# A change to a kernel

A Trainium2 kernel in Tile for eight cores. Each change is traced through the code before it is run; then its result is given, and at the end why.

## The inputs

From the reference program:

~~~python
D_MODEL = 2048
BATCH = 1
SEQ = 256
DEPTH = 2
N_MIXERS = 2
N_CONV_LAYERS = (DEPTH + 1) // 2
N_RWKV_LAYERS = DEPTH // 2
CONV_WIDTH = 3
HEAD_SIZE = 64
N_HEADS = D_MODEL // HEAD_SIZE
D_DECAY_LORA = 96
D_AAA_LORA = 96
D_GATE_LORA = 256
D_FF = 5632
RMS_EPS = 1e-6
GN_EPS = 64e-5
L2_EPS = 1e-12
kernel_name = "hybrid_shortconv_rwkv7_convffn"
_first_inputs = setup_float32
_narrow_inputs = setup_float32
~~~

The reference program's inputs, by name, type and shape, before any split over the cores:

~~~text
x: bfloat16 [1, 256, 2048]
norm_g: bfloat16 [2, 4, 2048]
sc_w_in: bfloat16 [1, 2048, 6144]
sc_conv: bfloat16 [1, 3, 2048]
sc_w_out: bfloat16 [1, 2048, 2048]
rw_mu: bfloat16 [1, 6, 2048]
rw_wr: bfloat16 [1, 2048, 2048]
rw_wk: bfloat16 [1, 2048, 2048]
rw_wv: bfloat16 [1, 2048, 2048]
rw_wo: bfloat16 [1, 2048, 2048]
rw_w0: bfloat16 [1, 2048]
rw_w1: bfloat16 [1, 2048, 96]
rw_w2: bfloat16 [1, 96, 2048]
rw_a0: bfloat16 [1, 2048]
rw_a1: bfloat16 [1, 2048, 96]
rw_a2: bfloat16 [1, 96, 2048]
rw_g1: bfloat16 [1, 2048, 256]
rw_g2: bfloat16 [1, 256, 2048]
rw_kk: bfloat16 [1, 2048]
rw_ka: bfloat16 [1, 2048]
rw_rk: bfloat16 [1, 32, 64]
rw_gn_g: bfloat16 [1, 2048]
rw_gn_b: bfloat16 [1, 2048]
ffn_w_up: bfloat16 [2, 2048, 11264]
ffn_conv: bfloat16 [2, 3, 11264]
ffn_conv_b: bfloat16 [2, 11264]
ffn_w_down: bfloat16 [2, 5632, 2048]
~~~

## The kernel

This version passes the check below. Parts that the changes do not touch are left out, as marked.

~~~python
from concourse import mybir
import concourse.bass as bass
ALU = mybir.AluOpType
AF = mybir.ActivationFunctionType
BF = mybir.dt.bfloat16
F32 = mybir.dt.float32
I32 = mybir.dt.int32
AXX = mybir.AxisListType.X
G = [list(range(8))]
AX = ("core_a", "core_b", "hbm")
D = 2048
KD = 16
FL = 704
DEC = -0.6065306597126334
def input_shard_spec():
    v = (None, AX)
    col = (None, None, AX)
    row = (None, AX, None)
    return {
        "sc_conv": col, "sc_w_out": row,
        "rw_wr": col, "rw_wk": col, "rw_wv": col, "rw_wo": row,
        "rw_w0": v, "rw_w2": col, "rw_a0": v, "rw_a2": col, "rw_g2": col,
        "rw_kk": v, "rw_ka": v, "rw_rk": row, "rw_gn_g": v, "rw_gn_b": v,
        "ffn_w_down": row,
    }
class Plan:
    def __init__(self):
        self.clk, self.ready, self.used, self.last = {}, {}, {}, {}
        self.dma, self.xch = 4.4, 0.0
        self.bulk = [False, False]
        self.cols = {}
    @staticmethod
    def key(ap):
        return getattr(getattr(ap, "tensor", None), "name", None)
    def start(self, op):
        t = self.clk.get(op.eng, 0.0)
        for k in op.reads:
            e, te = self.ready.get(k, (None, 0.0))
            t = max(t, te + (0.06 if e != op.eng else 0.0))
        return max(t, self.used.get(op.out, 0.0))
    def commit(self, op):
# ... lines 42 to 54 left out
    def __init__(self, plan, eng, fn, a, k, out, reads, cost, lat):
        self.plan, self.eng, self.fn, self.a, self.k = plan, eng, fn, a, k
        self.out, self.reads, self.cost, self.lat = out, reads, cost, lat
    def emit(self):
        self.fn(*self.a, **self.k)
        self.plan.commit(self)
def is_ap(x):
    return hasattr(x, "tensor") and hasattr(x, "ap")
def free_size(ap):
    n = 1
    for d in list(ap.shape)[1:]:
        n *= d
    return n
class Eng:
    def __init__(self, plan, eng, name, lazy):
        self._p, self._e, self._n, self._lazy = plan, eng, name, lazy
    def __getattr__(self, f):
# ... lines 72 to 74 left out
        def call(*a, **k):
            out = k["out"] if "out" in k else a[0]
            reads = [x for x in [*a, *k.values()] if is_ap(x) and x is not out]
            n = free_size(out)
            if f == "tensor_reduce":
# ... lines 80 to 86 left out
            elif self._n == "DVE":
                fast = 1.0
                if all(x.dtype == BF and self._p.key(x)[:3] not in ("mm_", "ax_") for x in [out, *reads]):
                    fast = {"tensor_tensor": 2.0, "tensor_copy": 4.0, "tensor_scalar": 4.0, "memset": 4.0}.get(f, 1.0)
                c, l = 0.07 + n / 960.0 / fast, 0.08
            else:
                c, l = 0.1 + n / 500.0, 0.1
            op = Op(self._p, self._n, fn, a, k, self._p.key(out), [self._p.key(x) for x in reads], c, l)
# ... lines 95 to 98 left out
def kernel(tc, ins, outs):
    nc = tc.nc
    plan = Plan()
    engs = ((nc.vector, "DVE"), (nc.scalar, "ACT"), (nc.gpsimd, "POOL"), (nc.tensor, "PE"))
    V, S, P, T = (Eng(plan, e, n, False) for e, n in engs)
    v, s_, p_, t_ = (Eng(plan, e, n, True) for e, n in engs)
    out = outs[0]
    pid = nc.sync.partition_id()
    from contextlib import ExitStack
    ET = mybir.EngineType
    with ExitStack() as es:
        const = es.enter_context(tc.sbuf_pool(name="const", bufs=1))
        wts = es.enter_context(tc.sbuf_pool(name="wts", bufs=1))
        acts = es.enter_context(tc.sbuf_pool(name="acts", bufs=1))
        ex = es.enter_context(tc.sbuf_pool(name="ex", bufs=2))
        wk = es.enter_context(tc.sbuf_pool(name="wk", bufs=2))
        sm = es.enter_context(tc.sbuf_pool(name="sm", bufs=2))
        dr = es.enter_context(tc.tile_pool(name="dr", bufs=1, space=bass.MemoryType.DRAM))
        pps = es.enter_context(tc.psum_pool(name="pps", bufs=2))
        rings = {}
        def ring(pool, name, dt, n):
            t = pool.tile([128, 512 if dt == F32 else 1024], dt, name=name)
            q = rings.setdefault(name, [])
            k = plan.key(t[:])
            if len(q) >= n:
                plan.used[k] = plan.last.get(q[-n], 0.0) + 0.06
            q.append(k)
            return t
        def bank(h, dt=F32):
            return ring(pps, f"mm_{h}", dt, 2)
        def abank(dt=F32, h=0):
            return ring(pps, f"ax_{h}", dt, 2)
        ident = const.tile([128, 128], BF, name="ident")
        V.memset(ident[:], 1.0)
        P.affine_select(out=ident[:], in_=ident[:], pattern=[[-1, 128]], compare_op=ALU.is_equal, fill=0.0,
                        base=0, channel_multiplier=1)
        slots = {}
        def wtile(shape, dt, tag, name):
            t = wts.tile(shape, dt, tag=tag, name=name)
            k = plan.key(t[:])
            if tag in slots:
                plan.used[k] = plan.last.get(slots[tag], 0.0)
            slots[tag] = k
            return t
        early = wtile([128, 6, D], BF, "wD", "early")
        xtok = []
        for h in range(2):
# ... lines 146 to 148 left out
        vrs = ex.tile([128, 6, 128], BF, tag="mix3", bufs=2, name="vrs")
# ... lines 150 to 156 left out
        def wdma(dst, src, paced=True):
            i = nc.sync.dma_start(out=dst, in_=src)
            n = 2 * free_size(dst) * 128 / 330e3
            k = plan.key(dst)
            plan.dma = max(plan.dma, plan.used.get(k, 0.0)) + n
            plan.ready[k] = ("DMA", plan.dma + 2.0)
            if paced and len(chain) >= 3:
                tc.add_manual_dep(i.ins, chain[-3].name,
                                  mybir.DependencyInfo(mybir.DependencyClass.Sync, mybir.DependencyReason.DATA),
                                  reason="pace")
            chain.append(i.ins)
        def kp(ap):
            return ap.rearrange("(k p) c -> p k c", p=128)
        xpad = dr.tile([8, D], BF, name="xpad")
        zrow = ex.tile([1, D], BF, tag="big", bufs=5, name="zrow")
# ... lines 172 to 175 left out
        P.dma_start(out=xpad[1:8, :], in_=ins["x"][0, 15:127:16, :])
        for n, nm in enumerate(("rw_w0", "rw_a0", "rw_kk", "rw_ka", "rw_gn_g", "rw_gn_b")):
            P.dma_start(out=vr3[6 + 2 * n:8 + 2 * n, :], in_=ins[nm].rearrange("a (m c) -> (a m) c", c=128))
        P.dma_start(out=vr3[18:20, :], in_=ins["rw_rk"][0].rearrange("(m q) c -> m (q c)", q=2))
        vr2 = vrs[:96, 1, :]
        for g, (j0, n) in enumerate(((1, 1), (4, 2), (2, 1), (0, 1), (3, 1))):
            r0 = (0, 1, 3, 4, 5)[g] * 16
            P.dma_start(out=vr2[r0:r0 + 16 * n, :], in_=ins["rw_mu"][0, j0:j0 + n].rearrange("j (k c) -> (j k) c", c=128))
# ... lines 184 to 191 left out
        for h in range(2):
            x17 = ex.tile([32, D], BF, tag="big", bufs=5, name="x17")
            x17s.append(x17)
            if h == 0:
                nc.sync.dma_start(out=x17[0:1, :], in_=xpad[bass.ds(pid, 1), :])
                nc.sync.dma_start(out=x17[1:17, :], in_=ins["x"][0, bass.ds(pid * 16, 16), :])
            else:
                nc.sync.dma_start(out=x17[0:17, :], in_=ins["x"][0, bass.ds(pid * 16 + 127, 17), :])
        fc = ins["ffn_conv"].rearrange("l t c -> (l t) c")
# ... lines 201 to 210 left out
        def load_up(l):
            w = wtile([128, KD, 2 * FL + 64], BF, "wup", "wup")
            for gu in range(2):
                for q in range(8):
                    o = (FL + 64) * gu
                    wdma(w[:, 2 * q:2 * q + 2, o:o + FL],
                         kp(ins["ffn_w_up"][l, 256 * q:256 * q + 256, bass.ds(pid * FL + 5632 * gu, FL)]))
                    if l == 0 and small:
                        small.pop(0)()
            return w
        def mid_up(w):
            V.tensor_copy(w[:, :, FL:FL + 64], w[:, :, 2 * FL:2 * FL + 64])
            return w
        def load_down(l, name):
            w = wtile([128, 6, D], BF, "wD", name)
            for q in range(5):
                wdma(w[:, q, :], ins["ffn_w_down"][l, 128 * q:128 * q + 128, :])
            V.memset(w[64:128, 5, :], 0.0)
            wdma(w[:64, 5, :], ins["ffn_w_down"][l, 640:704, :])
            return w
        ones_m = const.tile([128, 128], BF, name="ones_m")
        V.memset(ones_m[:], 1.0 / D)
        identf = const.tile([128, 128], F32, name="identf")
        V.tensor_copy(identf[:], ident[:])
        def blkmask(name, b):
            m = const.tile([128, 128], BF, name=name)
            P.memset(m[:], 1.0)
            n = 128 // b
            v = m[:].rearrange("p (n b) -> p n b", b=b)
            P.affine_select(out=v, in_=v, pattern=[[-b, n], [0, b]], compare_op=ALU.is_ge, fill=0.0,
                            base=0, channel_multiplier=1)
            P.affine_select(out=v, in_=v, pattern=[[b, n], [0, b]], compare_op=ALU.is_ge, fill=0.0,
                            base=b - 1, channel_multiplier=-1)
            return m
# ... lines 245 to 247 left out
        nup = const.tile([128, 128], BF, name="nup")
# ... lines 249 to 251 left out
        nlo = const.tile([128, 128], BF, name="nlo")
# ... lines 253 to 255 left out
        iup = const.tile([128, 128], BF, name="iup")
# ... lines 257 to 259 left out
        m_dT = const.tile([128, 128], BF, name="m_dT")
        P.tensor_tensor(out=m_dT[:], in0=nup[:], in1=b8[:], op=ALU.mult)
        m_d = const.tile([128, 128], BF, name="m_d")
        P.tensor_tensor(out=m_d[:], in0=nlo[:], in1=b8[:], op=ALU.mult)
        m_l3 = const.tile([128, 128], BF, name="m_l3")
        P.tensor_tensor(out=m_l3[:], in0=nlo[:], in1=b32[:], op=ALU.mult)
        m_l2 = const.tile([128, 128], BF, name="m_l2")
        P.tensor_tensor(out=m_l2[:], in0=m_l3[:], in1=m_d[:], op=ALU.subtract)
        P.tensor_tensor(out=m_l3[:], in0=nlo[:], in1=m_l3[:], op=ALU.subtract)
        hind = const.tile([128, 2], BF, name="hind")
        V.tensor_copy(hind[:], b64[:, 0:128:64])
        def bc4(m):
            return m[:].unsqueeze(1).to_broadcast([128, 4, 128])
        def vec_T(rows, n, name):
            ps = abank(BF)
            T.transpose(ps[:, :n], rows[:n, :], ident[:n, :n])
            t = const.tile([128, n], F32, name=name)
            V.tensor_copy(t[:], ps[:, :n])
            return t
        RS = 0.375
        def rsqrt_g(src, pp, n, eps, op=ALU.add, pre=None):
            x = sm.tile([128, n], F32, name="nx")
            if pre is not None:
                yield v.tensor_scalar(out=x[:pp], in0=src, scalar1=pre, scalar2=eps, op0=ALU.mult, op1=op)
            else:
                yield v.tensor_scalar(out=x[:pp], in0=src, scalar1=eps, scalar2=None, op0=op)
            t = sm.tile([128, n], I32, name="nt")
            yield v.tensor_scalar(out=t[:pp], in0=x[:pp].bitcast(I32), scalar1=1, scalar2=None, op0=ALU.logical_shift_right)
            y = sm.tile([128, n], F32, name="ny")
            yield v.tensor_scalar(out=y[:pp].bitcast(I32), in0=t[:pp], scalar1=-1.0, scalar2=float(0x5f3759df),
                            op0=ALU.mult, op1=ALU.add)
            a = sm.tile([128, n], F32, name="na")
# ... lines 292 to 294 left out
            c = sm.tile([128, n], F32, name="nb")
            yield v.scalar_tensor_tensor(out=c[:pp], in0=b[:pp], scalar=-10.0 / 3, in1=b[:pp], op0=ALU.add, op1=ALU.mult)
            y2 = sm.tile([128, n], F32, name="ny2")
            yield v.scalar_tensor_tensor(out=y2[:pp], in0=c[:pp], scalar=5.0, in1=y[:pp], op0=ALU.add, op1=ALU.mult)
            return y2
        def now(g):
            try:
                while True:
                    next(g).emit()
            except StopIteration as e:
                return e.value
        def rsqrt(*a, **k):
            return now(rsqrt_g(*a, **k))
        ng = vec_T(vr1, 128, "ng")
        V.tensor_scalar(out=ng[:], in0=ng[:], scalar1=RS, scalar2=None, op0=ALU.mult)
        def gvec(l, j):
            return ng[:, (l * 4 + j) * 16:(l * 4 + j) * 16 + 16]
        xT0 = []
        for h in range(2):
            junk = early[:, 4 + h, :]
            ss = sm.tile([128, 1], F32, name="ss0")
            S.activation(out=junk, in_=xtok[h], func=AF.Square, accum_out=ss[:])
            r = rsqrt(ss[:], 128, 1, 1e-6, pre=1.0 / D)
            xn = junk
            V.tensor_scalar(out=xn, in0=xtok[h], scalar1=r[:], scalar2=None, op0=ALU.mult)
            xt = early[:, h, :].rearrange("p (k t) -> p k t", t=128)
            for q in range(2):
                ps = abank(BF)
                pv = ps[:].rearrange("p (k t) -> p k t", t=128)
                for k in range(8):
                    T.transpose(pv[:, k, :], xn[:, (8 * q + k) * 128:(8 * q + k + 1) * 128], ident[:])
                V.tensor_tensor(out=xt[:, 8 * q:8 * q + 8, :], in0=pv,
                                in1=gvec(0, 0)[:, 8 * q:8 * q + 8].unsqueeze(2).to_broadcast([128, 8, 128]),
                                op=ALU.mult)
            xT0.append(xt)
        cv = const.tile([128, 32], F32, name="cv")
        cvh = const.tile([128, 8], F32, name="cvh")
        ka1 = const.tile([128, 2], F32, name="ka1")
        def make_cv():
            ps = abank(BF)
            T.transpose(ps[:, :32], vr3[:], ident[:32, :32])
            V.tensor_copy(cv[:], ps[:, :32])
            V.tensor_scalar(out=cv[:, 14:16], in0=cv[:, 14:16], scalar1=RS, scalar2=None, op0=ALU.mult)
            V.tensor_scalar(out=cvh[:], in0=cv[:, 6:14], scalar1=0.5, scalar2=None, op0=ALU.mult)
            V.tensor_scalar(out=ka1[:], in0=cvh[:, 6:8], scalar1=-1.0, scalar2=1.0, op0=ALU.mult, op1=ALU.add)
        def make_fv():
            fv = vec_T(vr4, 96, "fv")
            V.tensor_scalar(out=fv[:, 48:96], in0=fv[:, 48:96], scalar1=0.5, scalar2=None, op0=ALU.mult)
            for c0, cn in ((30, 6), (46, 2)):
                V.tensor_scalar(out=fv[64:128, c0:c0 + cn], in0=fv[64:128, c0:c0 + cn], scalar1=0.5, scalar2=None, op0=ALU.mult)
            W["fv"] = fv
        def fcol(l, gu, tap, i):
            c = 48 * gu + ((l * 3 + tap) * 5 + i if i < 5 else 30 + l * 3 + tap)
            return W["fv"][:, c:c + 1]
        def fbias(l, gu, i):
            c = 48 * gu + (36 + l * 5 + i if i < 5 else 46 + l)
            return W["fv"][:, c:c + 1]
        Wup0 = load_up(0)
        xres = []
        def make_xres():
            for h in range(2):
                x17 = x17s[h]
                ps = abank(BF)
                pv = ps[:, :288].rearrange("p (k t) -> p k t", t=18)
                for k in range(KD):
                    T.transpose(pv[:, k, 0:17], x17[:17, 128 * k:128 * k + 128], ident[:17, :17])
                xr = acts.tile([128, KD, 17], F32, name=f"xres{h}")
                V.tensor_copy(xr[:], pv[:, :, 0:17])
                xres.append(xr)
        side = [[], [], [], []]
        added, done = [0] * 4, [0] * 4
        def later(h, g):
            side[h].append(g)
            added[h] += 1
        def after(h, g):
            later(2 + h, g)
        def sider(h):
            while True:
                yield lambda: bool(side[h])
                yield from side[h].pop(0)
                done[h] += 1
        def settled(h, left=0):
            return lambda: added[h] - done[h] <= left
        def coll(h, sends):
            with tc.collective(replica_groups=G, shared_outs=[d[:] for d, _, _, _ in sends], sems=len(sends),
                               stream=f"s{h}") as cc:
                for (d, s, kind, pat), sem in zip(sends, cc.sems):
                    inc = cc.remote_dma_broadcast_einops(d[:], s[:], remote_sem=sem, **{kind: pat})
                    cc.wait_inc(sem, inc, acquire=[d[:]])
                    t = max(plan.ready.get(plan.key(s[:]), (0, 0.0))[1], plan.xch) + 0.5
                    plan.xch = t + free_size(d[:]) * 2 * 128 * 8 / 8 / 350e3
                    if plan.dma > t:
                        plan.xch += 1.8
                        plan.dma += 1.5
                    plan.ready[plan.key(d[:])] = ("X", plan.xch + 0.6)
        def make_mu():
            ps = abank(BF)
            T.transpose(ps[:, :96], vr2[:], ident[:96, :96])
            mu = const.tile([128, 2, 48], BF, name="mu")
            V.tensor_copy(mu[:].rearrange("p a b -> p (a b)"), ps[:, :96])
            W["mu"] = mu
        def out_proj(h, lhs, rhs, nk, halo, hook=None, lat=4.0):
            n, w = (129, 17) if halo else (128, 16)
            src = ex.tile([128, 8, KD, w], BF, name="a2s")
            def evac(mp, pv):
                a = pv.ap
                win = bass.AP(pv.tensor, pv.offset, [a[0], a[1], (16, 8), (1, w)])
                dst = src[:, :, 2 * mp:2 * mp + 2, :].rearrange("p s m t -> p m s t")
                if mp % 2:
                    yield s_.copy(dst, win)
                else:
                    yield v.tensor_copy(dst, win)
            for mp in range(8):
                yield settled(h, 1)
                ps = bank(h)
                pv = ps[:, :2 * n].rearrange("p (m t) -> p m t", t=n)
                for j in range(2):
                    m = 2 * mp + j
                    for k in range(nk):
                        yield t_.matmul(pv[:, j, :], lhsT=lhs(k, m), rhs=rhs(k), start=(k == 0), stop=(k == nk - 1))
                later(h, evac(mp, pv))
            yield settled(h)
            plan.bulk[h] = False
            rcv = ex.tile([128, 8, KD * w], BF, tag="big", bufs=5, name="a2r")
            coll(h, [(rcv, src[:].rearrange("p s m t -> p s (m t)"), "rearrange", "R p S f -> S p R f")])
            if hook:
                hook()
            ps = abank(h=h)
            for r in range(8):
                yield t_.matmul(ps[:, :KD * w], lhsT=ident[:], rhs=rcv[:, r, :], start=(r == 0), stop=(r == 7))
            return ps[:, :KD * w].rearrange("p (k t) -> p k t", t=w), w
        def stat(hp, w):
            sq = wk.tile([128, KD, 17], BF, name="sq", bufs=1)
            yield s_.activation(out=sq[:, :, :w], in_=hp, func=AF.Square)
            st = abank(h=h)
            for k in range(KD):
                yield t_.matmul(st[:, :w], lhsT=ones_m[:], rhs=sq[:, k, :w], start=(k == 0), stop=(k == KD - 1))
            return (yield from rsqrt_g(st[:, :w], 128, w, 1e-6))
        def kb(g, w):
            return g.unsqueeze(2).to_broadcast([128, KD, w])
        def tb(g, w):
            return g.unsqueeze(1).to_broadcast([128, KD, w])
        def post(h, hp, w, g1, g2):
            xr = xres[h][:, :, 17 - w:17]
            hg = wk.tile([128, KD, 17], F32, tag="f1k", bufs=4, name="hg")[:, :, :w]
            yield v.tensor_tensor(out=hg, in0=hp, in1=kb(g1, w), op=ALU.mult)
            r1 = yield from stat(hp, w)
            yield v.tensor_tensor(out=hg, in0=hg, in1=tb(r1[:, :w], w), op=ALU.mult)
            yield v.tensor_tensor(out=xr, in0=xr, in1=hg, op=ALU.add)
            if g2 is None:
                return None
            xg = wk.tile([128, KD, 17], F32, tag="f1k", bufs=4, name="xg")[:, :, :w]
            yield v.tensor_tensor(out=xg, in0=xr, in1=kb(g2, w), op=ALU.mult)
            r2 = yield from stat(xr, w)
            ln = ex.tile([128, KD, 17], BF, name="ln")[:, :, :w]
            yield v.tensor_tensor(out=ln, in0=xg, in1=tb(r2[:, :w], w), op=ALU.mult)
            return ln
        def gather(h, ln, w):
            s = ex.tile([128, KD, 16], BF, name="ags")
            yield v.tensor_copy(s[:], ln[:, :, w - 16:w])
            d = ex.tile([128, 8, KD, 16], BF, tag="big", bufs=5, name="agd")
            coll(h, [(d[:].rearrange("p r k t -> p r (k t)"), s[:].rearrange("p k t -> p (k t)"), "repeat", "R p f -> S p R f")])
            return d
        ch = acts.tile([128, 2, 258], BF, tag="hp0", name="ch")
        V.memset(ch[:, :, 0:2], 0.0)
        gb = acts.tile([128, 2, 258], BF, tag="hp1", name="gb")
        V.memset(gb[:, :, 0:1], 0.0)
        def mixer0(h):
            t0 = 128 * h
            hold = {}
            def evac(j, pv):
                if j == 1:
                    cs = hold["c"] = wk.tile([128, 2, 128], F32, tag="f1k", bufs=4, name="cs")
                    yield s_.copy(cs[:], pv)
                    return
                if j == 2:
# ... lines 471 to 474 left out
                    for m in range(2):
                        t1 = hold[m] = wk.tile([128, 128], F32, tag="u", bufs=6, name="ct")
# ... lines 477 to 485 left out
            for j in (1, 2, 0):
                yield settled(h, 1)
                ps = bank(h)
                pv = ps[:, :256].rearrange("p (m t) -> p m t", t=128)
                for m in range(2):
                    c = 256 * j + 128 * m
                    for k in range(KD):
                        yield t_.matmul(pv[:, m, :], lhsT=Win[:, k, c:c + 128], rhs=xT0[h][:, k, :],
                                        start=(k == 0), stop=(k == KD - 1))
                later(h, evac(j, pv))
            yield settled(h)
            return (yield from out_proj(h, lambda k, m: Wout[:, k, 128 * m:128 * m + 128], lambda k: gb[:, k, t0:t0 + 129], 2, True,
                                        (lambda: (make_cv(), make_fv(), make_mu(), make_xres())) if h == 0 else load_l0))
        def ffn(l, h, Wup, mid, Wd, xT, zc, act, halo, after_up=None):
            t0 = 128 * h
            ao = 1 if halo else 2
            def evac(i, pv, ng_):
                z = wk.tile([128, 2, 130], BF, name="z", bufs=3)
                zz = z[:, :ng_]
                yield s_.copy(zz[:, :, 2:130], pv[:, :ng_])
                yield p_.tensor_copy(zz[:, :, 0:2], zc[:, i, :ng_])
                yield p_.tensor_copy(zc[:, i, :ng_], zz[:, :, 128:130])
                u = []
                for gu in range(ng_):
                    t1 = wk.tile([128, 128], F32, tag="u", bufs=6, name=f"u{gu}")
                    yield s_.activation(out=t1[:], in_=pv[:, gu, :], func=AF.Identity, bias=fbias(l, gu, i), scale=fcol(l, gu, 2, i))
                    u.append(t1)
                after(h, arith(i, z, u, ng_))
            def arith(i, z, u, ng_):
# ... lines 515 to 520 left out
                if i == 5:
                    p = 64
                    u1 = wk.tile([128, 128], F32, tag="u", bufs=6, name="u1")
                    yield s_.copy(u1[:64], u[0][64:128])
                    u.append(u1)
                th = wk.tile([128, 128], F32, tag="u", bufs=6, name="th")
                yield s_.activation(out=th[:p], in_=u[0][:p], func=AF.Tanh, scale=0.5)
                yield v.scalar_tensor_tensor(out=th[:p], in0=th[:p], scalar=1.0, in1=u[0][:p], op0=ALU.add, op1=ALU.mult)
                yield v.tensor_tensor(out=act[:p, i, ao + t0:ao + 128 + t0], in0=th[:p], in1=u[1][:p], op=ALU.mult)
            plan.bulk[h] = True
            for i in range(6):
# ... lines 532 to 534 left out
                yield settled(2 + h, 1)
                ps = bank(h)
                pv = ps[:, :256].rearrange("p (m t) -> p m t", t=128)
                ng_ = 2 if i < 5 else 1
                for gu in range(ng_):
                    c = (FL + 64) * gu + 128 * i
                    for k in range(KD):
                        yield t_.matmul(pv[:, gu, :], lhsT=Wup[:, k, c:c + 128], rhs=xT[:, :, k, :],
                                        start=(k == 0), stop=(k == KD - 1))
                later(h, evac(i, pv, ng_))
# ... lines 545 to 549 left out
            def lhs(k, m):
                return Wd[:, k, 128 * m:128 * m + 128]
            def rhs(k):
                return act[:, k, t0:t0 + 129] if halo else act[:, k, t0 + 2:t0 + 130]
            return (yield from out_proj(h, lhs, rhs, 6, halo))
        def zbuf():
            zc = acts.tile([128, 6, 2, 2], BF, name="zc")
            V.memset(zc[:], 0.0)
            a = acts.tile([128, 6, 260], BF, name="act")
            V.memset(a[:, :, 0:1], 0.0)
            V.memset(a[64:128, 5, :], 0.0)
            return zc, a
        def mixes(h, ln):
            xx = ex.tile([128, 256], BF, tag="mix", bufs=2, name="xx")
            x3 = xx[:].rearrange("p (k t) -> p k t", t=16)
            yield v.tensor_tensor(out=x3, in0=ln[:, :, 0:16], in1=ln[:, :, 1:17], op=ALU.subtract)
            def mix(g, name):
                o = ex.tile([128, 3 * KD, 16], BF, tag="mix3", bufs=2, name=name)
                o4 = o[:].rearrange("p (a k) t -> p a k t", a=3)
                yield v.tensor_tensor(out=o4, in0=x3.unsqueeze(1).to_broadcast([128, 3, KD, 16]),
                                      in1=W["mu"][:, g].rearrange("p (a k) -> p a k", a=3).unsqueeze(3).to_broadcast([128, 3, KD, 16]), op=ALU.mult)
                yield v.tensor_tensor(out=o4, in0=o4, in1=ln[:, :, 1:17].unsqueeze(1).to_broadcast([128, 3, KD, 16]), op=ALU.add)
                return [o[:, 16 * a:16 * a + 16] for a in range(3)]
            mw, ma, mg = yield from mix(0, "mwag")
            ps = abank(h=h)
            for j, (src, c, n) in enumerate(((mw, 0, 96), (ma, 96, 96), (mg, 192, 128), (mg, 320, 128))):
                for k in range(KD):
                    yield t_.matmul(ps[:n, 16 * j:16 * j + 16], lhsT=W["W1"][:, k, c:c + n], rhs=src[:, k, :], start=(k == 0), stop=(k == KD - 1))
            hs = ex.tile([128, 4, 16], BF, name="hs")
            pv = ps[:, :64].rearrange("p (j t) -> p j t", t=16)
            yield v.memset(hs[96:128, 0:2, :], 0.0)
            yield s_.activation(out=hs[:96, 0, :], in_=pv[:96, 0, :], func=AF.Tanh)
            yield s_.copy(hs[:96, 1, :], pv[:96, 1, :])
            gt = wk.tile([128, 2, 16], F32, name="gt")
            yield s_.activation(out=gt[:], in_=pv[:, 2:4, :], func=AF.Tanh, scale=0.5)
            yield v.tensor_scalar(out=hs[:, 2:4, :], in0=gt[:], scalar1=0.5, scalar2=0.5, op0=ALU.mult, op1=ALU.add)
            mk, mr, mv = yield from mix(1, "mkrv")
            res = []
            sends = []
            for s, nm in ((hs[:], "hd"), (mk, "kd"), (mr, "rd"), (mv, "vd")):
                f = 64 if nm == "hd" else 256
                d = ex.tile([128, 8, f // 16, 16], BF, tag=("hd" if nm == "hd" else "big"), bufs=(2 if nm == "hd" else 5), name=nm)
                sends.append((d[:].rearrange("p r k t -> p r (k t)"), s.rearrange("p k t -> p (k t)"), "repeat", "R p f -> S p R f"))
# ... lines 593 to 597 left out
        def make_hpad():
            for h in range(2):
                hpad.append([])
                for n, nm in enumerate(("atp", "rtp")):
                    t = acts.tile([128, 2, 2, 128], BF, tag=f"hp{2 * h + n}", name=f"{nm}{h}")
                    for e in range(2):
                        P.memset(t[64 - 64 * e:128 - 64 * e, e], 0.0)
                    hpad[h].append(t)
        def rwkv(h, hd, kd, rd, vd):
            def proj(w, d, ms=(0, 1), pv=None):
                if pv is None:
                    pv = bank(h)[:, :256].rearrange("p (m t) -> p m t", t=128)
                for m in ms:
                    for k in range(KD):
                        yield t_.matmul(pv[:, m, :], lhsT=w[:, k, 128 * m:128 * m + 128], rhs=d[:, :, k, :], start=(k == 0), stop=(k == KD - 1))
                return pv
            def lora2(parts):
                ps = bank(h)
                pv = ps[:, :256].rearrange("p (m t) -> p m t", t=128)
                for m in range(2):
                    for n, (w, p, j) in enumerate(parts):
                        yield t_.matmul(pv[:, m, :], lhsT=w[:p, 128 * m:128 * m + 128], rhs=hd[:p, :, j, :], start=(n == 0), stop=(n == len(parts) - 1))
                return pv
            def t2(name, dt=BF, n=128):
                if dt == F32:
                    return wk.tile([128, 2, n], dt, tag="f1k", bufs=4, name=name)
                return wk.tile([128, 2, n], dt, name=name, bufs=(2 if name in ("bt", "kt", "gs", "bv", "vT") else 1))
            wps = yield from lora2([(W2w, 96, 0)])
            tw = t2("tw", F32)
            for m in range(2):
                yield s_.activation(out=tw[:, m, :], in_=wps[:, m, :], func=AF.Tanh, bias=cvh[:, 0 + m:1 + m], scale=0.5)
            ld = t2("ld", F32)
            yield v.tensor_scalar(out=ld[:], in0=tw[:], scalar1=0.5 * DEC, scalar2=0.5 * DEC, op0=ALU.mult, op1=ALU.add)
# ... lines 631 to 634 left out
            ncm = sm.tile([128, 2], F32, name="ncm")
            yield v.tensor_scalar(out=ncm[:].unsqueeze(2), in0=cl[:, :, 64:65], scalar1=-1.0, scalar2=None, op0=ALU.mult)
            ep, en = t2(f"ep{h}", BF, 129), t2("en", BF, 129)
            for m in range(2):
                yield s_.activation(out=ep[:, m, :], in_=cl[:, m, :], func=AF.Exp, bias=ncm[:, m:m + 1])
                yield s_.activation(out=en[:, m, :], in_=cl[:, m, :], func=AF.Exp, bias=cl[:, m, 64:65], scale=-1.0)
            aps = yield from lora2([(W2a, 96, 1)])
            ta = t2("ta", F32)
            for m in range(2):
                yield s_.activation(out=ta[:, m, :], in_=aps[:, m, :], func=AF.Tanh, bias=cvh[:, 2 + m:3 + m], scale=0.5)
            av = t2("av")
            yield v.tensor_scalar(out=av[:], in0=ta[:], scalar1=0.5, scalar2=0.5, op0=ALU.mult, op1=ALU.add)
# ... lines 647 to 650 left out
            gs = t2("gs")
            later(h, iter([s_.copy(gs[:], gps)]))
            yield settled(h)
            kps = yield from proj(W["krv"][:, 0], kd)
            ku, sq = t2("ku"), t2("ksq")
            for m in range(2):
                yield s_.activation(out=sq[:, m, :], in_=kps[:, m, :], func=AF.Square, scale=cv[:, 10 + m:11 + m])
                yield v.tensor_scalar(out=ku[:, m, :], in0=kps[:, m, :], scalar1=cv[:, 10 + m:11 + m], scalar2=None, op0=ALU.mult)
            k2 = t2("k2")
            yield v.tensor_tensor(out=k2[:], in0=kps, in1=kf[:], op=ALU.mult)
            rps = yield from proj(W["krv"][:, 1], rd, (0,))
            sps = abank(h=h)
            for m in range(2):
                yield t_.matmul(sps[:, 2 * m:2 * m + 2], lhsT=sq[:, m, :], rhs=hind[:], start=True, stop=True)
            yield from proj(W["krv"][:, 1], rd, (1,), rps)
            vps = yield from proj(W["krv"][:, 2], vd)
            vT = t2("vT")
            yield s_.copy(vT[:], vps)
            rn = yield from rsqrt_g(sps[:, 0:4], 128, 4, 1e-24, op=ALU.max)
            rb = wk.tile([128, 4, 64], F32, tag="f1k", bufs=4, name="rb")
            yield v.tensor_scalar(out=rb[:], in0=rn[:, :4].unsqueeze(2).to_broadcast([128, 4, 64]), scalar1=RS, scalar2=None, op0=ALU.mult)
            nps = abank(h=h)
            npv = nps[:, :256].rearrange("p (m t) -> p m t", t=128)
            for m in range(2):
                yield t_.matmul(npv[:, m, :], lhsT=rb[:, 2 * m:2 * m + 2, :].rearrange("p a b -> p (a b)"), rhs=identf[:], start=True, stop=True)
            kn = t2("kn")
            yield v.tensor_tensor(out=kn[:], in0=ku[:], in1=npv, op=ALU.mult)
            bt, kt = t2("bt"), t2("kt")
            atp, rtp = hpad[h]
            for e in range(2):
                b = 64 * e
                yield v.tensor_tensor(out=atp[b:b + 64, e], in0=kn[b:b + 64], in1=ep[b:b + 64, :, 0:128], op=ALU.mult)
            ba = t2("ba")
            yield v.tensor_tensor(out=ba[:], in0=kn[:], in1=av[:], op=ALU.mult)
            yield v.tensor_tensor(out=bt[:], in0=ba[:], in1=en[:, :, 1:129], op=ALU.mult)
            yield v.tensor_tensor(out=kt[:], in0=k2[:], in1=en[:, :, 1:129], op=ALU.mult)
            for e in range(2):
                b = 64 * e
                yield v.tensor_tensor(out=rtp[b:b + 64, e], in0=rps[b:b + 64], in1=ep[b:b + 64, :, 1:129], op=ALU.mult)
            rk = t2("rk")
            for m in range(2):
                yield v.scalar_tensor_tensor(out=rk[:, m, :], in0=rps[:, m, :], scalar=cv[:, 18 + m:19 + m], in1=k2[:, m, :], op0=ALU.mult, op1=ALU.mult)
            def heads(lhs, pad, aside=False):
                ps = bank(h) if aside else abank(h=h)
                pv = ps[:].rearrange("p (q t) -> p q t", t=128)
                for m in range(2):
                    yield t_.matmul(pv[:, 2 * m:2 * m + 2, :], lhsT=lhs[:, m, :], rhs=pad[:, :, m, :], start=True, stop=True)
                return pv
            def heads_t(pad, rhs):
                ps = abank(h=h)
                pv = ps[:].rearrange("p (q t) -> p q t", t=128)
                for q in range(4):
                    yield t_.matmul(pv[:, q, :], lhsT=pad[:, q % 2, q // 2, :], rhs=rhs[:, q // 2, :], start=True, stop=True)
                return pv
            SL = {"Dm": 0, "DT": 1, "L2": 2, "L3": 3, "MakT": 4, "MrbT": 5, "MrkT": 6, "i1": 7, "D2": 8, "D2T": 9,
                  "D4": 0, "Q1T": 1, "T8T": 8, "NT": 7, "N": 9, "Tn": 0, "V1": 1, "I20": 2, "TT0": 8, "I21": 3, "TT1": 2}
            def t4(name):
                return rkt[SL[name]]
            def late_mask(lhs, pad, m, name):
                pv = yield from heads(lhs, pad, True)
                t = t4(name)
                yield s_.copy(t[:], pv)
                yield p_.tensor_tensor(out=t[:], in0=t[:], in1=bc4(m), op=ALU.mult)
            if h == 1:
                yield lambda: "yA" in ev_
            p2 = yield from heads_t(atp, bt)
            Dm = t4("Dm")
            yield v.tensor_tensor(out=Dm[:], in0=p2, in1=bc4(m_d), op=ALU.mult)
            L3 = t4("L3")
            yield s_.copy(L3[:], p2)
            pT = yield from heads(bt, atp)
            DT = t4("DT")
            yield v.tensor_tensor(out=DT[:], in0=pT, in1=bc4(m_dT), op=ALU.mult)
            i1 = t4("i1")
            yield v.tensor_tensor(out=i1[:], in0=DT[:], in1=bc4(ident), op=ALU.add)
            L2 = t4("L2")
            yield p_.tensor_tensor(out=L2[:], in0=L3[:], in1=bc4(m_l2), op=ALU.mult)
            yield p_.tensor_tensor(out=L3[:], in0=L3[:], in1=bc4(m_l3), op=ALU.mult)
            def mm4(*terms):
                ps = abank(h=h)
                pv = ps[:].rearrange("p (q t) -> p q t", t=128)
                for q in range(4):
                    for n, (a, b) in enumerate(terms):
                        yield t_.matmul(pv[:, q, :], lhsT=(ident[:] if a is None else a[:, q, :]), rhs=(ident[:] if b is None else b[:, q, :]),
                                        start=(n == 0), stop=(n == len(terms) - 1))
                return pv
            def ev(name, *terms):
                pv = yield from mm4(*terms)
                t = t4(name)
                yield v.tensor_copy(t[:, 0:2], pv[:, 0:2])
                yield s_.copy(t[:, 2:4], pv[:, 2:4])
                return t
            D2 = yield from ev("D2", (DT, Dm))
            D2T = yield from ev("D2T", (Dm, DT))
            MakT = t4("MakT")
            later(h, late_mask(kt, atp, nup, "MakT"))
            D4 = yield from ev("D4", (D2T, D2))
            Q1T = yield from ev("Q1T", (D2, i1), (None, i1))
            MrbT = t4("MrbT")
            later(h, late_mask(bt, rtp, iup, "MrbT"))
            TT = yield from ev("T8T", (D4, Q1T), (None, Q1T))
            MrkT = t4("MrkT")
            later(h, late_mask(kt, rtp, iup, "MrkT"))
            vt = wk.tile([128, 4, 64], BF, name="vt", bufs=1)
            bv = t2("bv")
            def vtok():
                pst = bank(h, BF)
                for m in range(2):
                    yield t_.transpose(pst[:, 128 * m:128 * m + 128], vT[:, m, :], ident[:])
                yield s_.copy(vt[:].rearrange("p q c -> p (q c)"), pst[:, :256])
            def bonus():
                bps = bank(h)
                bpv = bps[:, :256].rearrange("p (m t) -> p m t", t=128)
                for m in range(2):
                    yield t_.matmul(bpv[:, m, :], lhsT=b64[:], rhs=rk[:, m, :], start=True, stop=True)
                yield v.tensor_tensor(out=bv[:], in0=bpv, in1=vT[:], op=ALU.mult)
                for m in range(2):
                    yield v.tensor_scalar(out=bv[:, m, :], in0=bv[:, m, :], scalar1=cv[:, 16 + m:17 + m], scalar2=None, op0=ALU.add)
            later(h, vtok())
            later(h, bonus())
            for lev, Lo in ((0, L2), (1, L3)):
                NT = yield from ev("NT", (Lo, TT))
                N = yield from ev("N", (TT, Lo))
                Tn = yield from ev("Tn", (TT, None))
                V1 = yield from ev("V1", (NT, Tn), (None, Tn))
                I2 = yield from ev(f"I2{lev}", (N, NT), (None, None))
                TT = yield from ev(f"TT{lev}", (V1, I2))
            yield settled(h)
            def mmv(terms):
                ps = abank(h=h)
                pv = ps[:, :256].rearrange("p (q c) -> p q c", c=64)
                for q in range(4):
                    ts = [f(q) for f in terms]
                    for n, (l_, r_) in enumerate(ts):
                        yield t_.matmul(pv[:, q, :], lhsT=l_, rhs=r_, start=(n == 0), stop=(n == len(ts) - 1))
                return pv
            def st_term(lhs, s):
                def f(q):
                    return lhs[:, q % 2, q // 2, :], s[:, q // 2, :]
                return f
            zt = [lambda q: (MakT[:, q, :], vt[:, q, :])]
            if h == 1:
                yield "S"
                sps2, epA = st8["S"]
                ecm = sm.tile([128, 2], F32, name="ecm")
                yield s_.activation(out=ecm[:].unsqueeze(2), in_=cl[:, :, 64:65], func=AF.Exp)
                yield v.tensor_tensor(out=ecm[:].unsqueeze(2), in0=ecm[:].unsqueeze(2), in1=epA[:, :, 128:129], op=ALU.mult)
                sp, sn = wk.tile([128, 2, 64], BF, name="sp"), wk.tile([128, 2, 64], BF, name="sn")
# ... lines 799 to 802 left out
            Z = wk.tile([128, 4, 64], BF, name="Z", bufs=1)
            yield v.tensor_copy(Z[:], zp)
            up = yield from mmv([lambda q: (TT[:, q, :], Z[:, q, :])])
            U = wk.tile([128, 4, 64], BF, name="U", bufs=1)
# ... lines 807 to 812 left out
            if h == 0:
                pst = bank(h, BF)
                for m in range(2):
                    yield t_.transpose(pst[:, 128 * m:128 * m + 128], bt[:, m, :], ident[:])
                    yield t_.transpose(pst[:, 256 + 128 * m:384 + 128 * m], kt[:, m, :], ident[:])
                bk = wk.tile([128, 2, 2, 128], BF, name="bk", bufs=1)
                yield s_.copy(bk[:].rearrange("p a m c -> p (a m c)"), pst[:, :512])
                sp_ = bank(h)
                spv = sp_[:, :256].rearrange("p (m e c) -> p m e c", m=2, e=2)
                for m in range(2):
                    yield t_.matmul(spv[:, m], lhsT=bk[:, 0, m, :], rhs=U[:, 2 * m:2 * m + 2, :], start=True, stop=False)
                    yield t_.matmul(spv[:, m], lhsT=bk[:, 1, m, :], rhs=vt[:, 2 * m:2 * m + 2, :], start=False, stop=True)
                ssb = wk.tile([128, 2, 64], F32, name="ssb", bufs=1)
                for e in range(2):
# ... lines 827 to 829 left out
            s1 = sm.tile([128, 4], F32, name="s1")
            yield v.tensor_reduce(out=s1[:], in_=yp, axis=AXX, op=ALU.add)
            yield v.tensor_scalar(out=s1[:], in0=s1[:], scalar1=1.0 / 64, scalar2=None, op0=ALU.mult)
            yc = wk.tile([128, 4, 64], F32, tag="f1k", bufs=4, name="yc")
            yield v.tensor_tensor(out=yc[:], in0=yp, in1=s1[:].unsqueeze(2).to_broadcast([128, 4, 64]), op=ALU.subtract)
            ysq = wk.tile([128, 4, 64], F32, tag="f1k", bufs=4, name="ysq")
            yield s_.activation(out=ysq[:], in_=yc[:], func=AF.Square)
            s2 = sm.tile([128, 4], F32, name="s2")
            yield v.tensor_reduce(out=s2[:], in_=ysq[:], axis=AXX, op=ALU.add)
            yr = yield from rsqrt_g(s2[:], 128, 4, 64e-5, pre=1.0 / 64)
            yn = wk.tile([128, 4, 64], BF, name="yn", bufs=1)
            yield v.tensor_tensor(out=yn[:], in0=yc[:], in1=yr[:, :4].unsqueeze(2).to_broadcast([128, 4, 64]), op=ALU.mult)
            pst = abank(BF, h)
            for m in range(2):
                yield t_.transpose(pst[:, 128 * m:128 * m + 128], yn[:, 2 * m:2 * m + 2, :].rearrange("p a c -> p (a c)"), ident[:])
            gy = t2("gy")
            yo = t2("yo", F32)
            for m in range(2):
                yield v.scalar_tensor_tensor(out=yo[:, m, :], in0=pst[:, 128 * m:128 * m + 128], scalar=cv[:, 14 + m:15 + m], in1=bv[:, m, :],
                                       op0=ALU.mult, op1=ALU.add)
            yield v.tensor_tensor(out=gy[:], in0=yo[:], in1=gs[:], op=ALU.mult)
            return (yield from out_proj(h, lambda k, m: W["Wo"][:, k, 128 * m:128 * m + 128], lambda k: gy[:, k, :], 2, False))
        ev_ = set()
        W = {}
        def load_l0():
# ... lines 855 to 863 left out
            wkrv = wtile([128, 3, KD, 256], BF, "wA", "wkrv")
            for j, nm in enumerate(("rw_wk", "rw_wr", "rw_wv")):
                for q in range(2):
                    wdma(wkrv[:, j, 8 * q:8 * q + 8, :], kp(ins[nm][0, 1024 * q:1024 * q + 1024, :]))
# ... lines 868 to 872 left out
        def get_mid(l, w):
            if ("mid", l) not in W:
                W["mid", l] = mid_up(w)
            return W["mid", l]
        def load_wo():
            wo = wtile([128, 2, D], BF, "wo", "wo")
            for q in range(2):
                wdma(wo[:, q, :], ins["rw_wo"][0, 128 * q:128 * q + 128, :])
            W["Wo"] = wo
        def load_l1():
            W["up1"] = load_up(1)
        def load_d1():
            W["Wd1"] = load_down(1, "wD")
            W["z1"] = zbuf()
            ev_.add("wo")
        W2w = wts.tile([96, 256], BF, name="w2w")
        W2a = wts.tile([96, 256], BF, name="w2a")
        W2g = wts.tile([128, 2, 256], BF, name="w2g")
        onesf = const.tile([128, 1], F32, name="onesf")
        V.memset(onesf[:], 1.0)
        rkt = [acts.tile([128, 4, 128], BF, name=f"rkt{i}") for i in range(10)]
        def half(h):
            hp, w = yield from mixer0(h)
            ln = yield from post(h, hp, w, gvec(0, 1), gvec(0, 2))
            ev_.add(("mx", h))
            xT = yield from gather(h, ln, 17)
# ... lines 899 to 903 left out
            z0, a0 = W["z0"]
            hp, w = yield from ffn(0, h, Wup0, lambda: get_mid(0, Wup0), W["Wd0"], xT, z0, a0, True, load_l1 if h == 1 else None)
            if h == 1:
                load_d1()
            ev_.add("ffn0" + "AB"[h])
            ln = yield from post(h, hp, w, gvec(0, 3), gvec(1, 0))
            m = yield from mixes(h, ln)
            hp, w = yield from rwkv(h, *m)
            ln = yield from post(h, hp, w, gvec(1, 1), gvec(1, 2))
            xT = yield from gather(h, ln, 16)
            yield "wo"
# ... lines 915 to 918 left out
            z1, a1 = W["z1"]
            hp, w = yield from ffn(1, h, W["up1"], lambda: get_mid(1, W["up1"]), W["Wd1"], xT, z1, a1, False)
            ev_.add("ffn1" + "AB"[h])
            yield from post(h, hp, w, gvec(1, 3), None)
            if h == 1:
                yield "outA"
            if h == 0:
                W["ot"] = ex.tile([128, 1024], BF, tag="a2s", name="ot")
                W["od"] = wtile([128, 8, 1024], BF, "wA", "od")
            od, ot = W["od"], W["ot"]
            s = ex.tile([128, KD, 16], BF, name="ags")
# ... lines 930 to 945 left out
            def step(x):
                try:
                    x[1] = next(x[0])
                except StopIteration:
                    x[1] = None
# ... lines 951 to 980 left out
~~~

## The check

Each version is built for the chip and then run in the instruction-level simulator with its race detector on. The run must end, and the outputs must be finite and agree with the reference within bounds. A version can fail by a data race, a semaphore race, a deadlock, NaN or inf, wrong values, a read of memory that it has not written, or a refusal by the build. The simulator fills memory that was never written with NaN and refuses most reads of bytes that still belong to an earlier tile. Tile gives a tile its slot at its first write; tiles of one tag take their slots in the order in which the code first writes them, while other ready work may be reordered; a deadlock over slots is found when the kernel is built. The race detector takes semaphore waits and drains, with what follows from them, as order. Queue order serves between TensorE's matmuls and transposes, except in the row-tile case below; on another engine it does not order a compute instruction's write after an earlier compute instruction's read, whatever the distance. It also counts as data races, when nothing orders them, two engines on one PSUM bank and 32-partition quadrant, reads included; two matmuls from different row tiles of one tiling mode into one bank and quadrant; and two Pool instructions in which different Q7 cores both read or both write the same 16 partitions, the cores being counted from each operand's start partition. A wait on an engine's compute instruction covers its earlier compute instructions. Most reads of SBUF or PSUM bytes last written under another tensor's name are refused, padding included.

## Change 1, to the kernel above

~~~diff
--- before.py
+++ after.py
@@ -114,10 +114,10 @@
         wk = es.enter_context(tc.sbuf_pool(name="wk", bufs=2))
         sm = es.enter_context(tc.sbuf_pool(name="sm", bufs=2))
         dr = es.enter_context(tc.tile_pool(name="dr", bufs=1, space=bass.MemoryType.DRAM))
-        pps = es.enter_context(tc.psum_pool(name="pps", bufs=2))
+        pps = es.enter_context(tc.psum_pool(name="pps", bufs=1))
         rings = {}
-        def ring(pool, name, dt, n):
-            t = pool.tile([128, 512 if dt == F32 else 1024], dt, name=name)
+        def ring(name, dt, n):
+            t = pps.tile([128, 512 if dt == F32 else 1024], dt, tag=name, bufs=n, name=name)
             q = rings.setdefault(name, [])
             k = plan.key(t[:])
             if len(q) >= n:
@@ -125,9 +125,11 @@
             q.append(k)
             return t
         def bank(h, dt=F32):
-            return ring(pps, f"mm_{h}", dt, 2)
+            return ring(f"mm_{h}", dt, 2)
         def abank(dt=F32, h=0):
-            return ring(pps, f"ax_{h}", dt, 2)
+            return ring(f"ax_{h}", dt, 1)
+        def tbank(dt=F32):
+            return ring("tx", dt, 2)
         ident = const.tile([128, 128], BF, name="ident")
         V.memset(ident[:], 1.0)
         P.affine_select(out=ident[:], in_=ident[:], pattern=[[-1, 128]], compare_op=ALU.is_equal, fill=0.0,
@@ -319,7 +321,7 @@
             V.tensor_scalar(out=xn, in0=xtok[h], scalar1=r[:], scalar2=None, op0=ALU.mult)
             xt = early[:, h, :].rearrange("p (k t) -> p k t", t=128)
             for q in range(2):
-                ps = abank(BF)
+                ps = bank(q, BF)
                 pv = ps[:].rearrange("p (k t) -> p k t", t=128)
                 for k in range(8):
                     T.transpose(pv[:, k, :], xn[:, (8 * q + k) * 128:(8 * q + k + 1) * 128], ident[:])
@@ -423,7 +425,7 @@
             for r in range(8):
                 yield t_.matmul(ps[:, :KD * w], lhsT=ident[:], rhs=rcv[:, r, :], start=(r == 0), stop=(r == 7))
             return ps[:, :KD * w].rearrange("p (k t) -> p k t", t=w), w
-        def stat(hp, w):
+        def stat(h, hp, w):
             sq = wk.tile([128, KD, 17], BF, name="sq", bufs=1)
             yield s_.activation(out=sq[:, :, :w], in_=hp, func=AF.Square)
             st = abank(h=h)
@@ -438,14 +440,14 @@
             xr = xres[h][:, :, 17 - w:17]
             hg = wk.tile([128, KD, 17], F32, tag="f1k", bufs=4, name="hg")[:, :, :w]
             yield v.tensor_tensor(out=hg, in0=hp, in1=kb(g1, w), op=ALU.mult)
-            r1 = yield from stat(hp, w)
+            r1 = yield from stat(h, hp, w)
             yield v.tensor_tensor(out=hg, in0=hg, in1=tb(r1[:, :w], w), op=ALU.mult)
             yield v.tensor_tensor(out=xr, in0=xr, in1=hg, op=ALU.add)
             if g2 is None:
                 return None
             xg = wk.tile([128, KD, 17], F32, tag="f1k", bufs=4, name="xg")[:, :, :w]
             yield v.tensor_tensor(out=xg, in0=xr, in1=kb(g2, w), op=ALU.mult)
-            r2 = yield from stat(xr, w)
+            r2 = yield from stat(h, xr, w)
             ln = ex.tile([128, KD, 17], BF, name="ln")[:, :, :w]
             yield v.tensor_tensor(out=ln, in0=xg, in1=tb(r2[:, :w], w), op=ALU.mult)
             return ln
@@ -691,13 +693,13 @@
             for m in range(2):
                 yield v.scalar_tensor_tensor(out=rk[:, m, :], in0=rps[:, m, :], scalar=cv[:, 18 + m:19 + m], in1=k2[:, m, :], op0=ALU.mult, op1=ALU.mult)
             def heads(lhs, pad, aside=False):
-                ps = bank(h) if aside else abank(h=h)
+                ps = abank(h=h) if aside else tbank()
                 pv = ps[:].rearrange("p (q t) -> p q t", t=128)
                 for m in range(2):
                     yield t_.matmul(pv[:, 2 * m:2 * m + 2, :], lhsT=lhs[:, m, :], rhs=pad[:, :, m, :], start=True, stop=True)
                 return pv
             def heads_t(pad, rhs):
-                ps = abank(h=h)
+                ps = tbank()
                 pv = ps[:].rearrange("p (q t) -> p q t", t=128)
                 for q in range(4):
                     yield t_.matmul(pv[:, q, :], lhsT=pad[:, q % 2, q // 2, :], rhs=rhs[:, q // 2, :], start=True, stop=True)
@@ -726,19 +728,22 @@
             L2 = t4("L2")
             yield p_.tensor_tensor(out=L2[:], in0=L3[:], in1=bc4(m_l2), op=ALU.mult)
             yield p_.tensor_tensor(out=L3[:], in0=L3[:], in1=bc4(m_l3), op=ALU.mult)
-            def mm4(*terms):
-                ps = abank(h=h)
-                pv = ps[:].rearrange("p (q t) -> p q t", t=128)
-                for q in range(4):
-                    for n, (a, b) in enumerate(terms):
-                        yield t_.matmul(pv[:, q, :], lhsT=(ident[:] if a is None else a[:, q, :]), rhs=(ident[:] if b is None else b[:, q, :]),
-                                        start=(n == 0), stop=(n == len(terms) - 1))
-                return pv
+            turn = [0]
             def ev(name, *terms):
-                pv = yield from mm4(*terms)
                 t = t4(name)
-                yield v.tensor_copy(t[:, 0:2], pv[:, 0:2])
-                yield s_.copy(t[:, 2:4], pv[:, 2:4])
+                turn[0] += 1
+                for g in range(2):
+                    ps = bank(h) if turn[0] % 2 else tbank()
+                    pv = ps[:, :256].rearrange("p (q t) -> p q t", t=128)
+                    for q in range(2):
+                        for n, (a, b) in enumerate(terms):
+                            yield t_.matmul(pv[:, q, :], lhsT=(ident[:] if a is None else a[:, 2 * g + q, :]),
+                                            rhs=(ident[:] if b is None else b[:, 2 * g + q, :]),
+                                            start=(n == 0), stop=(n == len(terms) - 1))
+                    if g:
+                        yield s_.copy(t[:, 2:4], pv)
+                    else:
+                        yield v.tensor_copy(t[:, 0:2], pv)
                 return t
             D2 = yield from ev("D2", (DT, Dm))
             D2T = yield from ev("D2T", (Dm, DT))
@@ -754,12 +759,12 @@
             vt = wk.tile([128, 4, 64], BF, name="vt", bufs=1)
             bv = t2("bv")
             def vtok():
-                pst = bank(h, BF)
+                pst = abank(BF, h)
                 for m in range(2):
                     yield t_.transpose(pst[:, 128 * m:128 * m + 128], vT[:, m, :], ident[:])
                 yield s_.copy(vt[:].rearrange("p q c -> p (q c)"), pst[:, :256])
             def bonus():
-                bps = bank(h)
+                bps = abank(h=h)
                 bpv = bps[:, :256].rearrange("p (m t) -> p m t", t=128)
                 for m in range(2):
                     yield t_.matmul(bpv[:, m, :], lhsT=b64[:], rhs=rk[:, m, :], start=True, stop=True)
~~~

### Trace

1. The hunks in order:
   - `pps` goes from `bufs=2` to `bufs=1`. `ring` loses its `pool` argument and passes `tag=name, bufs=n`.
   - `bank(h)`: tag `mm_h`, 2 slots. `abank`: tag `ax_h`, now 1 slot. New `tbank`: tag `tx`, 2 slots, shared by both halves.
   - The `xT0` transposes move from `abank(BF)` to `bank(q, BF)`.
   - `stat` gains `h`, and both calls in `post` pass it.
   - `heads` with `aside` moves to `abank(h=h)`, without it to `tbank()`. `heads_t` moves to `tbank()`.
   - `mm4` is removed. `ev` now does two groups of two heads, each with its own bank: `bank(h)` on odd turns and `tbank()` on even ones.
   - `vtok` and `bonus` move from `bank` to `abank`.

2. PSUM space. Every ring tile is 512 fp32 or 1024 bf16, which is 2 KiB, one bank. Before: four names of two, 8 banks. After: `mm_0` 2, `mm_1` 2, `ax_0` 1, `ax_1` 1, `tx` 2, again 8. The Trainium skill's PSUM page gives 8 banks per partition, so the total fits exactly. Per-tile `tag=` and `bufs=` are used the same way in other pools (`bufs=5` for `big` in a pool of 2).

3. `ring` with n = 1: on the second call `len(q) >= 1`, so `q[-1]` is the previous tile. The index is valid. `plan` estimates times. A `tx` key is absent from the `("mm_", "ax_")` test, but every `tbank` tile is F32, so the all-bf16 condition is false anyway.

4. `xT0`: for h = 0, q = 0 takes `mm_0` and q = 1 takes `mm_1`; h = 1 takes the second slot of each. Eight transposes of 128 columns fill 1024 bf16, one bank. Input and output are both bf16. The `V.tensor_tensor` that evacuates each tile is emitted at once, before a third `mm_0` tile exists. Nothing is left live there.

5. Can one `ax_h` slot be held by a tile whose last reader is emitted only after the next tile's first write? `out_proj` returns `hp` in `ax_h`. `post` reads it in `hg = hp * g1`, then `stat` reads it in `activation(... in_=hp, func=AF.Square)`. Only then is `st = abank(h=h)` written by matmuls. After that `post` uses `hg` and `xr`, never `hp`. The first `st` is read by the opening `tensor_scalar` of `rsqrt_g`, emitted before the second `st` is written. Three omitted lines of `rsqrt_g` lie after that; the printed ones before and after work on `x`, `y`, `b`, `c`. This closes.

6. The old `stat` took `h` from the enclosing scope, left at 1 by earlier loops. So both halves used `ax_1`. With one slot, half 0's `st` could have met a live half 1 `hp`. The new parameter sends half 0 to `ax_0`, so each `ax_h` has only its own half, plus default-argument callers on `ax_0`.

7. Those callers are `vec_T`, `make_cv`, `make_mu` and `make_xres`. The last three, with `make_fv`, run eagerly in half 0's hook, between its `coll` and its `ps = abank(h=h)`. Each transposes and copies out immediately; `make_xres` does this twice in turn. Half 0 has no live `ax_0` there, since its earlier matmuls used `bank` and `vec_T` copies out immediately. The other hook, `load_l0`, is partly left out; its printed lines are DMAs.

8. `mixes`: `ps` is read by the Tanh, the copy and the `gt` Tanh before any later `abank`. In `rwkv`, `sps` is written between the two halves of the r projection and read by `rsqrt_g(sps[:, 0:4], ...)`. `nps` is first written after that and is read by `kn`. By then `ax_h` is free.

9. Side generators in `rwkv` that use `abank`: `late_mask` three times, then `vtok`, then `bonus`. `sider` runs one at a time with `yield from side[h].pop(0)`, and each evacuates its bank before ending. Does the main chain of the same half touch `ax_h` meanwhile? From the first `later(h, late_mask(...))`, it runs only `ev`, on `bank(h)` and `tbank()`. The next main user is `mmv`, after `yield settled(h)`, which means none left. So one live `ax_h` tile at a time.

10. The `mmv` tiles: `zp` is copied to `Z` before `up`. `up` must reach `U` before the y product can use it, though the lines 807-812 that do so are left out. `yp` is read by the `s1` reduction and by `yc`; only afterwards does `pst = abank(BF, h)` come. The final output lines 930-945 are left out, so their PSUM use cannot be checked.

11. `mm_h` during `ev`: `wps`, `aps`, `gps`, `kps`, `vps` have all been read. `rps` has its last reader in `rk`, emitted before `heads_t`. Side work no longer takes `bank(h)` here. Odd turns allocate two `mm_h` tiles: group 0 is copied by VectorE, group 1 by ScalarE, each before the next odd turn.

12. `tx` first trips: `p2` slot 0, read by `Dm` and `L3`; `pT` slot 1, read by `DT`. Turn 1 (`D2`) uses `bank`. Turn 2 (`D2T`) writes two `tx` tiles, copied out in order. Middle: turn 6 is the first `NT`, on `tx`. Last: turn 17 is `TT1`, on `bank`, after 5 + 12 calls. A chain has no `tx` tile with an unissued reader when it starts the next.

13. Do the halves contend for `tx`? Half 1 waits at `yield lambda: "yA" in ev_` before its `heads_t`. The line that adds `yA` is left out. Even if they overlapped, each chain would hold at most one unevacuated `tx` tile, and there are two slots. Half 0 finishes its `ev` calls before its `mmv` calls.

14. In-place hazard: group 0 now writes `t[:, 0:2]` before group 1's matmuls read. Does any result share a `rkt` slot with an operand still needed? `Q1T` (1) reads 8 and 7; `D4` (0) reads 9 and 8; `T8T` (8) reads 0 and 1; `I20` (2) reads 9 and 7, after `L2` was used; `TT0` (8) reads 1 and 2; `I21` (3) reads 9 and 7; `TT1` (2) reads 1 and 3. None overlaps, and heads 2-3 are disjoint from heads 0-1. `SL` slots 4-6 belong to side work alone.

15. Shapes and flags: `pv = ps[:, :256]` is [128, 2, 128], matching `t[:, 0:2]` and `t[:, 2:4]`. Operand index `2 * g + q` runs 0, 1, 2, 3. Each `q` accumulation closes before the next `start`. The skill's PSUM page says `first_mm` clears bits over the bank but not data, so the finished column block survives.

16. Bank conflicts: the old `ev` had VectorE and ScalarE read one bank; now each reads its own. In `vtok`, `pst` is bf16 transposes of 128 columns, an even contiguous run, read by ScalarE only after Tile's dependency. No engine gains an illegal operand: Pool work in `late_mask` still reads the SBUF copy.

17. Weighing: 8 banks fit, data paths and indices agree, and every single-slot tile has its printed readers emitted before its successor. The riskiest access is `st` in the single `ax_h` slot, closed by the `Square` on `hp` being emitted first in `stat`. What remains is a slot deadlock in left-out lines or from a changed emission order in the omitted merge. No printed line leads there, so the forecast is a pass.

Verdict before the run: it passes the check (chance of passing: 77 in 100).

### Result

The version passed the check.

## Why change 1 passed

A near version deadlocked:

~~~text
concourse.bass_interp.DeadlockException: Deadlock detected!
Tile ax_1_2726 (needed by I-2734, InstMatmult from kernel.py::59) is waiting for a slot of tag 'ax_1' (without tag= or offset=, a tile's tag is its name) of pool 'pps' (bufs=1); all of that tag's slots are held by ax_1_2708.
If the tiles on a line above must be live at the same time, raise bufs= for their tag or give some of them another tag.
Core 0, ins I-2735, InstMatmult from kernel.py::59 deadlocked waiting for instruction I-2734, InstMatmult from kernel.py::59 to start in instruction I-2735
[cut]
~~~

From that version to this one:

~~~diff
--- before.py
+++ after.py
@@ -426,5 +426,5 @@
                 yield t_.matmul(ps[:, :KD * w], lhsT=ident[:], rhs=rcv[:, r, :], start=(r == 0), stop=(r == 7))
             return ps[:, :KD * w].rearrange("p (k t) -> p k t", t=w), w
-        def stat(hp, w):
+        def stat(h, hp, w):
             sq = wk.tile([128, KD, 17], BF, name="sq", bufs=1)
             yield s_.activation(out=sq[:, :, :w], in_=hp, func=AF.Square)
@@ -441,5 +441,5 @@
             hg = wk.tile([128, KD, 17], F32, tag="f1k", bufs=4, name="hg")[:, :, :w]
             yield v.tensor_tensor(out=hg, in0=hp, in1=kb(g1, w), op=ALU.mult)
-            r1 = yield from stat(hp, w)
+            r1 = yield from stat(h, hp, w)
             yield v.tensor_tensor(out=hg, in0=hg, in1=tb(r1[:, :w], w), op=ALU.mult)
             yield v.tensor_tensor(out=xr, in0=xr, in1=hg, op=ALU.add)
@@ -448,5 +448,5 @@
             xg = wk.tile([128, KD, 17], F32, tag="f1k", bufs=4, name="xg")[:, :, :w]
             yield v.tensor_tensor(out=xg, in0=xr, in1=kb(g2, w), op=ALU.mult)
-            r2 = yield from stat(xr, w)
+            r2 = yield from stat(h, xr, w)
             ln = ex.tile([128, KD, 17], BF, name="ln")[:, :, :w]
             yield v.tensor_tensor(out=ln, in0=xg, in1=tb(r2[:, :w], w), op=ALU.mult)
~~~

The tightest place is the half-1 result tile. `out_proj` leaves `hp` in `ax_1`, which now has one slot, and `post` reads `hp` in `hg` and again in `activation(out=sq[:, :, :w], in_=hp, func=AF.Square)`. Only after that does `stat` first write `st = abank(h=h)`. With `h` passed in, half 0's `st` goes to `ax_0` and half 1's to `ax_1`, so each slot's successor is written after its own half's last read of `hp`.

The near version differs only in `def stat(hp, w)` and its two calls. There `h` is not `stat`'s own; it comes from the enclosing `kernel` scope, where the printed `for h in range(2)` loops leave it at 1. Both halves' `st` then use `ax_1`. The message names that tag: `ax_1_2726`, needed by matmul I-2734, waits for the slot held by `ax_1_2708`. The message names no source variables; likely one is half 0's `st` and the other a half 1 tile such as `hp`.

The passing kernel before the change had the same lookup, but `ax_1` had two slots there. The rule, from the message: tiles live at the same time need as many slots as there are of them.

The trace in hindsight. Steps 5 and 6 decided it: the `Square` read of `hp` precedes `st`, and the new parameter separates the halves. Step 6 foresaw the near version's fault.

Step 16's contrast between the old and the new `ev` matches the code. Recounted: 8 banks, 5 + 12 = 17 turns, sixth turn the first `NT`. 

Step 10 rested on left-out lines 807-812 and 930-945, step 13 in part on the line adding `yA`, and step 7 partly on `load_l0`. The pass settles the slot-deadlock doubt of step 17 for this build; it settles nothing about the chip.

To carry over. When a PSUM tag shared by interleaved generators drops to one slot, check that every helper picks the tag from its own caller's half, not from a variable of an enclosing scope that both halves share, and that the old tile's last read is emitted before the new tile's first write.
